# A change to a kernel

A Trainium2 kernel in Tile. Each change is traced through the code before it is run; then its result is given, and at the end why.

## The inputs

From the reference program:

~~~python
D_MODEL = 1024
BATCH = 1
SEQ = 512
DEPTH = 2
N_MIXERS = 2
CHUNK = 64
A_HEADS = 8
A_DK = 128
A_DV = 128
A_CONV = 5
A_W = A_HEADS * A_DK
A_VW = A_HEADS * A_DV
A_CONV_CH = 2 * A_W + A_VW
A_IN = 2 * A_W + 2 * A_VW + 4 * A_HEADS
B_HEADS = 4
B_DK = 128
B_DV = 256
B_RANK = 16
B_TAU = 16.0
B_KW = B_HEADS * B_DK
B_VW = B_HEADS * B_DV
B_IN = 2 * B_KW + 2 * B_VW + 2 * B_RANK
D_FF = 4 * D_MODEL
DEEPNORM_ALPHA = (2 * DEPTH) ** 0.25
DEEPNORM_BETA = (8 * DEPTH) ** -0.25
LN_EPS = 1e-5
RMS_EPS = 1e-6
N_A_LAYERS = (DEPTH + 1) // 2
N_B_LAYERS = DEPTH // 2
kernel_name = "hybrid_gdn_gla_deepnorm_encoder"
F32 = jnp.float32
_drawn_inputs = setup_inputs
def setup_inputs(seed: int = 0) -> dict:
    key = jax.random.key(seed)
    ks = jax.random.split(key, 20)
    nrm = jax.random.normal
    x = nrm(ks[0], (BATCH, SEQ, D_MODEL), F32)
    a_w_in = nrm(ks[1], (N_A_LAYERS, D_MODEL, A_IN), F32) * D_MODEL ** -0.5
    a_conv = nrm(ks[2], (N_A_LAYERS, A_CONV, A_CONV_CH), F32) * A_CONV ** -0.5
    a_alog = jnp.log(jax.random.uniform(ks[3], (N_A_LAYERS, 2, A_HEADS), F32, 1.0, 16.0))
    dt = jnp.exp(jax.random.uniform(ks[4], (N_A_LAYERS, 2, A_HEADS), F32, math.log(1e-3), math.log(1e-1)))
    a_dt_bias = dt + jnp.log(-jnp.expm1(-dt))
    a_norm_g = 1.0 + 0.02 * nrm(ks[5], (N_A_LAYERS, A_DV), F32)
    a_w_out = nrm(ks[6], (N_A_LAYERS, A_VW, D_MODEL), F32) * (A_VW ** -0.5 * DEEPNORM_BETA)
    b_w_in = nrm(ks[7], (N_B_LAYERS, D_MODEL, B_IN), F32) * D_MODEL ** -0.5
    b_gate_w2 = nrm(ks[8], (N_B_LAYERS, 2, B_RANK, B_KW), F32) * B_RANK ** -0.5
    b_gate_b = 0.1 * nrm(ks[9], (N_B_LAYERS, 2, B_KW), F32)
    b_norm_g = 1.0 + 0.02 * nrm(ks[10], (N_B_LAYERS, B_DV), F32)
    b_w_out = nrm(ks[11], (N_B_LAYERS, B_VW, D_MODEL), F32) * (B_VW ** -0.5 * DEEPNORM_BETA)
    ln1_g = 1.0 + 0.02 * nrm(ks[12], (DEPTH, D_MODEL), F32)
    ln1_b = 0.02 * nrm(ks[13], (DEPTH, D_MODEL), F32)
    mlp_w1 = nrm(ks[14], (DEPTH, D_MODEL, D_FF), F32) * D_MODEL ** -0.5
    mlp_w2 = nrm(ks[15], (DEPTH, D_FF, D_MODEL), F32) * (D_FF ** -0.5 * DEEPNORM_BETA)
    ln2_g = 1.0 + 0.02 * nrm(ks[16], (DEPTH, D_MODEL), F32)
    ln2_b = 0.02 * nrm(ks[17], (DEPTH, D_MODEL), F32)
    return {"x": x, "a_w_in": a_w_in, "a_conv": a_conv, "a_alog": a_alog, "a_dt_bias": a_dt_bias,
            "a_norm_g": a_norm_g, "a_w_out": a_w_out, "b_w_in": b_w_in, "b_gate_w2": b_gate_w2,
            "b_gate_b": b_gate_b, "b_norm_g": b_norm_g, "b_w_out": b_w_out, "ln1_g": ln1_g,
            "ln1_b": ln1_b, "mlp_w1": mlp_w1, "mlp_w2": mlp_w2, "ln2_g": ln2_g, "ln2_b": ln2_b}
def setup_inputs(seed=0):
    import zlib
    import numpy as np
    out = dict(_drawn_inputs(seed))
    spreads = {}
    factors = {'a_norm_g': 8.0, 'b_gate_b': 6.308, 'b_norm_g': 8.0}
    for name, (base, spread) in spreads.items():
        noise = np.random.default_rng([zlib.crc32(name.encode()), seed]).standard_normal(out[name].shape)
        drawn = base * np.exp(spread * noise) if base else spread * noise
        out[name] = __import__('jax').numpy.asarray(drawn.astype(out[name].dtype))
    for name, factor in factors.items():
        out[name] = (out[name] * factor).astype(out[name].dtype)
    return out
~~~

## The kernel

This version passes the check below. Parts that the changes do not touch are left out, as marked.

~~~python
import contextlib
import math
import numpy as np
import concourse.bass as bass
from concourse import mybir
from concourse.masks import make_identity
F32 = mybir.dt.float32
F32R = mybir.dt.float32r
BF16 = mybir.dt.bfloat16
F16 = mybir.dt.float16
AF = mybir.ActivationFunctionType
ALU = mybir.AluOpType
AX = mybir.AxisListType
PSUM = bass.MemoryType.PSUM
P = 128
S = 512
D = 1024
KT = D // P
NT = S // P
# ... lines 20 to 23 left out
class Ctx:
    def __init__(self, tc, nc, pools):
        self.tc, self.nc = tc, nc
        self.const, self.big, self.wst, self.whl, self.small = pools
        nc_ = nc
        self.ident = self.const.tile([P, P], F32, name="ident")
        make_identity(nc_, self.ident[:, :])
        self.xth = self.xtl = self.xt = None
# ... lines 32 to 34 left out
    def dma(self, out, in_):
        self.dma_i += 1
        eng = self.nc.sync
        eng.dma_start(out, in_)
# ... lines 39 to 63 left out
            self.psum = {tag: es.enter_context(self.tc.tile_pool(name="ps" + tag, bufs=n, space=PSUM))
                         for tag, n in bufs.items()}
            yield
    def bank(self, shape, dt, name, tag):
        return self.psum[tag].tile(list(shape), dt, name=name, tag=tag)
    def split(self, src, shape, pool=None):
        nc = self.nc
        if pool is None:
            hi = self.whl.tile(shape, F32R, name="wh", tag="wh")
            lo = self.whl.tile(shape, F32R, name="wl", tag="wl")
        else:
            pool, hi, lo, bufs = pool
            hi = pool.tile(shape, F32R, name=hi, tag=hi, bufs=bufs)
            lo = pool.tile(shape, F32R, name=lo, tag=lo, bufs=bufs)
        nc.scalar.copy(hi, src)
        self.low = nc.vector.tensor_tensor(lo, src, hi.bitcast(F32), ALU.subtract)
        return hi, lo
    def wcols(self, w, c0, n=P, pool=None):
        st = self.wst.tile([P, KT, n], F32, name="wst", tag="wst")
        self.dma(st, w[:, c0:c0 + n].rearrange("(k p) n -> p k n", p=P))
        return self.split(st, [P, KT, n], pool)
    def wrows(self, w, r0, c0, pool=None):
        st = self.wst.tile([P, 2, 512], F32, name="wst", tag="wst")
        self.dma(st, w[r0:r0 + 2 * P, c0:c0 + 512].rearrange("(k p) n -> p k n", p=P))
        return self.split(st, [P, 2, 512], pool)
    def mm3(self, ps, ah, al, bh, bl, start, stop, stick=False, **kw):
        mm = self.nc.tensor.matmul
        mm(ps, ah, bh, start=start, stop=False, **kw)
        with self.tc.high_priority() if stick else contextlib.nullcontext():
            mm(ps, ah, bl, start=False, stop=False, **kw)
            mm(ps, al, bh, start=False, stop=stop, **kw)
    def proj_cm(self, w, c0, tag, n=P, name="pj", parts=None):
        wh, wl = parts or self.wcols(w, c0, n)
        ps = self.bank([P, S], F32, name=name, tag=tag)
        for k in range(KT):
            self.mm3(ps[:n, :], wh[:, k, :], wl[:, k, :], self.xth[:, k, :], self.xtl[:, k, :],
                     k == 0, k == KT - 1)
        return ps
    def proj_halves(self, specs, between=None):
        between = between or {}
        out = [self.bank([P, S], F32, name=name, tag=tag) for _, name, tag in specs]
        for hf in range(2):
            sl = slice(hf * 256, hf * 256 + 256)
            for i, (ps, ((wh, wl), _, _)) in enumerate(zip(out, specs)):
                n = wh.shape[-1]
                for k in range(KT):
                    if hf == 0 and (i, k) in between:
                        between[i, k]()
                    self.mm3(ps[:n, sl], wh[:, k, :], wl[:, k, :], self.xth[:, k, sl], self.xtl[:, k, sl],
                             k == 0, k == KT - 1)
        return out
    def new_x(self):
        self.xth = self.big.tile([P, KT, S], F32R, name="xth", tag="xth")
        self.xtl = self.big.tile([P, KT, S], F32R, name="xtl", tag="xtl")
    def xpose(self, t, src, tags=("tp",), qs=(0, 1), warm=None):
        nc = self.nc
        for q in qs:
            ps = self.bank([P, 4, P], F32, name="tp", tag=tags[(2 * t + q) % len(tags)])
            for i in range(4):
                k = 4 * q + i
                nc.tensor.transpose(ps[:, i, :], src[:, k * P:(k + 1) * P], self.ident)
            if warm:
                warm()
            hi = self.xth[:, 4 * q:4 * q + 4, t * P:(t + 1) * P]
            lo = self.xtl[:, 4 * q:4 * q + 4, t * P:(t + 1) * P]
            if self.cols is not None:
# ... lines 130 to 135 left out
            last = nc.scalar.copy(hi, ps)
            nc.vector.tensor_tensor(lo, ps, hi.bitcast(F32), ALU.subtract)
        return last
    def xposes(self, t, *tags):
        src = self.xt[t]
        return [lambda q=q, tag=tag: self.xpose(t, src, (tag,), (q,)) for q, tag in enumerate(tags)]
    def ln_cols(self, t, g, b):
        for i, v in enumerate((g, b)):
            ins = self.nc.gpsimd.dma_start(t[:, i, :], v.rearrange("(k p) -> p k", p=P), allow_slow_non_contiguous=True)
            self.after(ins, self.low)
    def whiten(self, xs):
        nc = self.nc
        st = self.small.tile([P, 2, 6], F32, name="bst", tag="bst1", bufs=3)
# ... lines 149 to 151 left out
        for q in range(2):
            nc.vector.bn_stats(st[:, q, :], xs[q])
        nc.vector.bn_aggr(mv, st)
        self.rsqrt(rstd, mv[:, 1:2], 1, 1.0, LN_EPS)
        nc.vector.scalar_tensor_tensor(nmr, mv[:, 0:1], -1.0, rstd, ALU.mult, ALU.mult)
        for q in range(2):
            nc.scalar.activation(xs[q], xs[q], AF.Identity, scale=rstd[:, 0:1], bias=nmr[:, 0:1])
    def affine(self, t, par):
        for q, x in enumerate(self.xh(t)):
            self.nc.vector.tensor_tensor(x, x, par[q], ALU.mult)
            self.nc.vector.tensor_tensor(x, x, par[2 + q], ALU.add)
    def rsqrt(self, out, x, n, scale, eps):
# ... lines 164 to 167 left out
        if isinstance(eps, float):
            nc.vector.tensor_scalar(v, x, -0.5 * scale, -0.5 * eps, ALU.mult, ALU.add)
        else:
            nc.vector.scalar_tensor_tensor(v, x, -0.5 * scale, eps, ALU.mult, ALU.subtract)
# ... lines 172 to 179 left out
    def load_ln(self, g, b, tile, after=None):
        out = []
        for i in range(4):
            t = tile(i)
            src = (g, b)[i // 2]
            ins = self.nc.gpsimd.dma_start(t, src[512 * (i % 2):512 * (i % 2) + 512].partition_broadcast(P))
# ... lines 186 to 189 left out
    def layernorm(self, z, out, par, last=False, split=1):
        nc = self.nc
        w = 512 // split
        st = self.small.tile([P, 2 * split, 6], F32, name="bst", tag=f"bst{split}", bufs=(4, 3, 2)[split])
        mv = self.small.tile([P, 2], F32, name="bmv", tag="bmv")
        rstd = self.small.tile([P, 1], F32, name="rstd", tag="rstd")
        for i in range(2 * split):
            nc.vector.bn_stats(st[:, i, :], z[i // split][:, i % split * w:i % split * w + w])
        nc.vector.bn_aggr(mv, st)
        self.rsqrt(rstd, mv[:, 1:2], 1, 1.0, LN_EPS)
        for q in range(2):
            nc.vector.scalar_tensor_tensor(out[q], z[q], mv[:, 0:1], par[q], ALU.subtract, ALU.mult)
# ... lines 202 to 209 left out
    def xh(self, t):
        return [self.xt[t][:, 0:512], self.xt[t][:, 512:1024]]
    def out_part(self, w, ks, lhs, z, tag, hf):
        nc = self.nc
        ws = [self.wrows(w, k * P, hf * 512) for k in ks[::2]]
        for t in range(NT):
            ps = self.bank([P, 512], F32, name="oa", tag=tag)
            sl = slice(t * P, (t + 1) * P)
            for i, k in enumerate(ks):
                ah, al = lhs(k, sl)
                wh, wl = ws[i // 2]
                self.mm3(ps, ah, al, wh[:, i % 2, :], wl[:, i % 2, :], i == 0, i == len(ks) - 1)
            nc.vector.scalar_tensor_tensor(z[t][hf], z[t][hf], ALPHA, ps, ALU.mult, ALU.add)
    def out_pieces(self, w, ks, lhs, z, tag, halves=(0, 1), piece=2):
        for hf in halves:
            ws = [self.wrows(w, k * P, hf * 512) for k in ks[::2]]
            for t in range(NT):
                ps = self.bank([P, 512], F32, name="oa", tag=tag)
                sl = slice(t * P, (t + 1) * P)
                for i, k in enumerate(ks):
                    ah, al = lhs(k, sl)
                    wh, wl = ws[i // 2]
# ... lines 232 to 236 left out
    def out_last(self, w, ks, lhs, z, tags, par, homes=None, xtags=("tp",), late=0, room=None):
        nc = self.nc
        homes = iter(homes or [None] * len(ks))
        ws = [[self.wrows(w, k * P, hf * 512, next(homes)) for k in ks[::2]] for hf in range(2)]
        banks = {}
        self.cols = room and (par, room)
        def part(t, hf, js):
            sl = slice(t * P, (t + 1) * P)
# ... lines 245 to 248 left out
            for i in js:
                ah, al = lhs(ks[i], sl)
                wh, wl = ws[hf][i // 2]
# ... lines 252 to 272 left out
def mlp(c, w1, w2, g, b, left, before=None, out=None):
    tc, nc = c.tc, c.nc
    V, A, T = nc.vector, nc.scalar, nc.tensor
    G = 4
# ... lines 277 to 279 left out
    with c.banks(pj=2, X=2, Y=2, Z=2), tc.tile_pool(name="mlp", bufs=2) as pool:
# ... lines 281 to 294 left out
        def load(gi, i, j, after=None):
            for q in range(2):
                load_part(gi, i, j, q, after)
        def load_part(gi, i, j, q, after=None):
# ... lines 299 to 351 left out
        def pairs(op, hs):
            raws, ws = {}, {}
# ... lines 354 to 357 left out
                    raws[n, i] = t = c.wst.tile([P, KT, P], F32, name="wst", tag="wst")
# ... lines 359 to 387 left out
            for n in range(N):
# ... lines 389 to 394 left out
                X = bank()
# ... lines 396 to 430 left out
        def pair(src, where="ah"):
            return c.split(src, [P, HF, HT], pool=ring(where))
        def add(t, hf, ps, op=ALU.add, cs=slice(0, 512)):
            xs = c.xh(t)[hf][:, cs]
# ... lines 435 to 460 left out
        def seconds(hs, tail):
# ... lines 462 to 486 left out
            for m, (gi, i) in enumerate(seq):
                nx = seq[m + 1] if m + 1 < len(seq) else None
                if i == 1:
                    X, Y = banks("X"), banks("Y")
# ... lines 491 to 494 left out
                for u in range(4):
                    q, j = divmod(u, 2)
                    wh, wl = parts[gi, i][q]
                    ah, al = left[gi, i]
                    sl = slice(j * P, (j + 1) * P)
# ... lines 500 to 521 left out
        def last(gi, hs):
            a, ws = {}, {}
            def home(tag, shape):
                if tag == "wst":
                    return c.wst.tile(shape, F32R, name=tag, tag=tag)
                if tag in ("wh", "wl"):
                    return c.whl.tile(shape, F32R, name=tag, tag=tag)
                return pool.tile(shape, F32R, name=tag, tag=tag, bufs={"w2r": 8, "w2h": 3, "w2l": 3, "ah": 2, "al": 2}[tag])
            def two(x, shape, hi, lo):
                hi, lo = home(hi, shape), home(lo, shape)
# ... lines 532 to 560 left out
            def part(ps, t, hf, ks, cs=slice(0, 512)):
                sl = slice(t % 2 * P, t % 2 * P + P)
                for k in ks:
                    wh, wl = ws[4 * hf + k // 2]
# ... lines 565 to 596 left out
        specs = [(c.wcols(w1, f * P, pool=ring("ah") if f == 3 else None), "pj", ("pj", "pj", "X", "X")[f]) for f in range(4)]
# ... lines 598 to 604 left out
        with c.in_order(mybir.EngineType.PE), c.in_order(mybir.EngineType.Pool):
            hs = {0: h}
            tail = last(G - 1, hs)
            units = seconds(hs, tail)
            halves = c.proj_halves(specs, between)
# ... lines 610 to 645 left out
def load_x(c, x, tags, zero):
    c.new_xt()
    c.new_x()
    for t in range(NT):
        c.dma(c.xt[t], x[t * P:(t + 1) * P, :])
    idle = c.bank([P, S], F32, name="idle", tag="pj")
# ... lines 652 to 658 left out
def sel_masks(c, pool, tmp, mark):
# ... lines 660 to 662 left out
    for w in (1, 2, 4, 8, 16, 32, 64, 128):
# ... lines 664 to 667 left out
        if w < P:
            nc.gpsimd.affine_select(out=f, in_=f, compare_op=ALU.is_ge, fill=0.0, base=0,
                                    pattern=[[-w, P // w], [0, w]], channel_multiplier=1)
            nc.gpsimd.affine_select(out=f, in_=f, compare_op=ALU.is_ge, fill=0.0, base=w - 1,
                                    pattern=[[w, P // w], [0, w]], channel_multiplier=-1)
        fl = f.rearrange("p a b -> p (a b)")
        if w != 2:
# ... lines 675 to 677 left out
            else:
                nc.gpsimd.tensor_tensor(prev, fl, prev, ALU.subtract)
# ... lines 680 to 683 left out
B_H, B_DV = 4, 256
class GlaConst:
# ... lines 686 to 688 left out
    def fetch(self, c, pool, gate_b, norm_g):
        nc = c.nc
        self.gb = pool.tile([P, 2, B_H], F32, name="gb", bufs=1)
        ins = nc.gpsimd.dma_start(self.gb, gate_b.rearrange("n (h p) -> p n h", p=P), allow_slow_non_contiguous=True)
        c.after(ins, c.low)
        self.ngb = pool.tile([P, 2, B_H], F32, name="ngb", bufs=1)
        nc.gpsimd.tensor_scalar(self.ngb, self.gb, -1.0, None, ALU.mult)
        self.gcol = pool.tile([P, B_DV // P], F32, name="gcol", bufs=1)
        ins = nc.gpsimd.dma_start(self.gcol, norm_g.rearrange("(i p) -> p i", p=P), allow_slow_non_contiguous=True)
        c.after(ins, c.low)
def gla(c, gc, w_in, gate_w2, w_out, cols):
    tc, nc = c.tc, c.nc
    H = B_H
    with c.banks(ac=2, tp=2, pj=4), tc.tile_pool(name="gla", bufs=2) as pool:
        oth = pool.tile([P, KT, S], F32R, name="oth", tag="oth", bufs=1)
        otl = pool.tile([P, KT, S], F32R, name="otl", tag="otl", bufs=1)
        G3 = 96
        gst = c.wst.tile([P, KT, G3], F32, name="gst", tag="wst")
        base = 2 * H * P + 2 * H * B_DV
        for i in range(3):
            c.dma(gst[:, :, 32 * i:32 * i + 32], w_in[:, base:base + 32].rearrange("(k p) n -> p k n", p=P))
        gwh, gwl = c.split(gst, [P, KT, G3])
        specs = [((gwh, gwl), "gps", "ac")]
        specs += [(c.wcols(w_in, c0), nm, "pj") for c0, nm in ((0, "pjq"), (H * P, "pjk"))]
        with c.in_order(mybir.EngineType.PE):
            gps, *qk0 = c.proj_halves(specs, dict(zip(((2, 0), (2, 4)), c.xposes(NT - 1, "tp", "tp"))))
        low = slice(64, 96)
        gl3 = pool.tile([G3, S], F32R, name="gl3", tag="gl3", bufs=1)
        nc.scalar.copy(gl3, gps[:G3, :])
        nc.vector.tensor_tensor(gl3[low, :], gps[low, :], gl3[low, :].bitcast(F32), ALU.subtract)
        w2f = c.wst.tile([G3, 2, S], F32, name="w2f", tag="wst")
        nc.gpsimd.memset(w2f, 0.0)
        for d in range(2):
            for i in range(3):
                r = 32 * i + 16 * d
                c.dma(w2f[r:r + 16, d, :], gate_w2[d])
        low = slice(32, 64)
        w23 = pool.tile([G3, 2, S], F32R, name="w23", tag="w23", bufs=1)
        nc.scalar.copy(w23, w2f)
        nc.vector.tensor_tensor(w23[low], w2f[low], w23[low].bitcast(F32), ALU.subtract)
        g = (gl3, w23, gc.gb, gc.ngb, gc.gcol)
        heads = [GlaHead(c, pool, h, w_in, g, gc.masks, oth, otl) for h in range(H)]
        z = [c.xh(t) for t in range(NT)]
        lhs = lambda k, sl: (oth[:, k, sl], otl[:, k, sl])
        early = list(range(KT // 2))
        with c.in_order(mybir.EngineType.PE):
            list(heads[0].qk(qk0))
            heads[0].gates(0)
            heads[0].gates(1)
            def stream():
                for h in range(H):
                    yield from heads[h].vr()
                    yield from heads[h + 1].qk() if h + 1 < H else c.out_pieces(w_out, early, lhs, z, "pj")
# ... lines 742 to 763 left out
        return c.out_last(w_out, list(range(KT // 2, KT)), lhs, z, ("pj",), cols,
                          [None, (pool, "v", "sr", 2), (pool, "F", "F", 2), (pool, "v", "sr", 2)], late=2,
                          room=lambda: pool.tile([P, 4, P], F32, name="yt", tag="kh", bufs=2))
class GlaHead:
    def __init__(self, c, pool, h, w_in, consts, masks, oth, otl):
        self.c, self.pool, self.h, self.w_in = c, pool, h, w_in
        self.consts, self.masks, self.oth, self.otl = consts, masks, oth, otl
    def t2(self, name, bufs=2):
        return self.pool.tile([P, S], F32, name=name, tag=name, bufs=bufs)
    def gates(self, d):
        c, h = self.c, self.h
        V, A = c.nc.vector, c.nc.scalar
        gl3, w23, gb, ngb, _ = self.consts
        if d == 0:
            self.F = self.pool.tile([P, 2, S], F32, name="F", tag="F", bufs=2)
        ps = c.bank([P, S], F32, name="lg", tag="tp")
        c.nc.tensor.matmul(ps, w23[:, d, h * P:(h + 1) * P], gl3, start=True, stop=True)
        e = self.t2("ge", 1)
        A.activation(e, ps, AF.Abs, bias=gb[:, d, h:h + 1])
# ... lines 783 to 785 left out
        A.activation(r, ps, AF.Relu, bias=ngb[:, d, h:h + 1], scale=-1.0)
        V.tensor_tensor(r, r, e, ALU.add)
        A.activation(self.F[:, 1 - d, :], r, AF.Exp, scale=-1.0 / 16.0)
    def qk(self, ps=None):
        c, h = self.c, self.h
        A = c.nc.scalar
        self.q, self.k = self.t2("q"), self.t2("k")
        for i, (t, nm) in enumerate(((self.q, "pjq"), (self.k, "pjk"))):
            if ps is None:
                wh, wl = c.wcols(self.w_in, (i * B_H + h) * P)
                bk = c.bank([P, S], F32, name=nm, tag="pj")
                for k in range(KT):
                    c.mm3(bk, wh[:, k, :], wl[:, k, :], c.xth[:, k, :], c.xtl[:, k, :], k == 0, k == KT - 1)
                    if k % 2:
                        if k == KT - 1:
# ... lines 801 to 804 left out
    def keep(self, i, t, ps):
        if i == 0:
            self.c.nc.scalar.mul(t, ps, float(P) ** -0.5)
        else:
            self.c.nc.scalar.copy(t, ps)
    def vr(self):
        c, h, pool = self.c, self.h, self.pool
        A = c.nc.scalar
# ... lines 813 to 816 left out
        ps = None
        for q in range(KT // 2):
            st = c.wst.tile([P, 2, 2 * B_DV], F32, name="wst", tag="wst")
            rows = slice(2 * q * P, 2 * (q + 1) * P)
            for i, c0 in enumerate((v0, r0)):
                c.dma(st[:, :, i * B_DV:(i + 1) * B_DV], self.w_in[rows, c0:c0 + B_DV].rearrange("(k p) n -> p k n", p=P))
            wh, wl = c.split(st, [P, 2, 2 * B_DV])
            if ps is None:
                ps = [c.bank([P, 2 * B_DV], F32, name="pjv", tag="pj") for _ in range(NT)]
            for t in range(NT):
                sl = slice(t * P, (t + 1) * P)
                for j in range(2):
                    k = 2 * q + j
                    c.mm3(ps[t], c.xth[:, k, sl], c.xtl[:, k, sl], wh[:, j, :], wl[:, j, :], k == 0, k == KT - 1)
# ... lines 831 to 836 left out
    def levels(self):
        c, pool, q, k = self.c, self.pool, self.q, self.k
        V, A, T = c.nc.vector, c.nc.scalar, c.nc.tensor
        t2 = self.t2
        F = self.F
        self.E = E = pool.tile([P, 2, S], F32, name="E", tag="E", bufs=1)
# ... lines 843 to 849 left out
        def score(kh, qh):
            ps = c.bank([P, NT, P], F32, name="scp", tag="ac")
            for n in range(NT):
                sl = slice(n * P, (n + 1) * P)
# ... lines 854 to 885 left out
    def states(self, behind, level):
        c, pool, q, k, v, sc = self.c, self.pool, self.q, self.k, self.v, self.sc
        V, A, T = c.nc.vector, c.nc.scalar, c.nc.tensor
        t2 = self.t2
        F, E = self.F, self.E
# ... lines 891 to 926 left out
        for n in (1, 2, 0, 3):
# ... lines 928 to 930 left out
            sl = slice(n * P, (n + 1) * P)
            ops = c.bank([P, B_DV], F32, name="op", tag=("ac", "tp")[n % 2])
            mm = [(sc[:, n, :], v[:, n, :])] + [(qd[d][:, sl], states[d][n]) for d in range(2) if n in states[d]]
# ... lines 934 to 936 left out
            A.copy(o, ops)
# ... lines 938 to 940 left out
    def norm(self):
        c, h = self.c, self.h
        V, A, T = c.nc.vector, c.nc.scalar, c.nc.tensor
# ... lines 944 to 948 left out
        for i in range(2):
            ps = c.bank([P, NT, P], F32, name="otp", tag="tp")
            for n in range(NT):
                T.transpose(ps[:, n, :], self.ob[n][:, i * P:(i + 1) * P], c.ident)
            hi = self.oth[:, 2 * h + i, :].rearrange("p (n t) -> p n t", n=NT)
            lo = self.otl[:, 2 * h + i, :].rearrange("p (n t) -> p n t", n=NT)
            A.mul(hi, ps, gcol[:, i:i + 1])
            V.scalar_tensor_tensor(lo, ps, gcol[:, i:i + 1], hi.bitcast(F32), ALU.mult, ALU.subtract)
A_H = 8
NEG = -1e30
class GdnConst:
    def __init__(self, c, pool, pz, w_in, a_log, dt_bias, conv_w, norm_g, behind):
        self.c, self.pool = c, pool
        nc = c.nc
        G, V = nc.gpsimd, nc.vector
# ... lines 964 to 972 left out
        with c.in_order(mybir.EngineType.Pool):
            self.gates(w_in, a_log, dt_bias, conv_w, norm_g, behind)
            self.masks()
    def tri(self, t, d, strict, keep, drop):
        G = self.c.nc.gpsimd
        first = G.memset(t, keep)
        G.affine_select(out=t, in_=t, compare_op=ALU.is_gt if strict else ALU.is_ge, fill=drop, base=0,
                        pattern=[[1 - 2 * d, P]], channel_multiplier=2 * d - 1)
        return first
    def masks(self):
        c, pool = self.c, self.pool
        G = c.nc.gpsimd
        self.idb = pool.tile([P, P], BF16, name="idb", bufs=1)
        G.tensor_copy(self.idb, c.ident)
        self.idh = pool.tile([P, P], F16, name="idh", bufs=1)
        G.tensor_copy(self.idh, c.ident)
        self.mi = [pool.tile([P, P], BF16, name=f"mi{d}", bufs=1) for d in range(2)]
        for d in range(2):
            t = pool.tile([P, P], F32, name="tri", tag="sn", bufs=10)
            self.tri(t, d, False, 0.0, NEG)
            G.tensor_copy(self.mi[d], t)
        self.nd = pool.tile([P, P], F16, name="nd", bufs=1)
        G.tensor_scalar(self.nd, c.ident, -1.0, 1.0, ALU.mult, ALU.add)
# ... lines 996 to 999 left out
        for w in (4, 8, 16, 32, 64):
            f = pool.tile([P, P], F32, name="blk", tag="sn", bufs=10)
            G.memset(f, 1.0)
            fv = f.rearrange("p (a b) -> p a b", b=w)
            G.affine_select(out=fv, in_=fv, compare_op=ALU.is_ge, fill=0.0, base=0,
                            pattern=[[-w, P // w], [0, w]], channel_multiplier=1)
            G.affine_select(out=fv, in_=fv, compare_op=ALU.is_ge, fill=0.0, base=w - 1,
                            pattern=[[w, P // w], [0, w]], channel_multiplier=-1)
            if w == 4:
                G.tensor_copy(self.same4, f)
                G.tensor_tensor(self.nd4, f, c.ident, ALU.subtract)
            else:
                m = pool.tile([P, NT, P], F16, name=f"off{w // 2}", bufs=1)
                G.tensor_tensor(m, f.unsqueeze(1).to_broadcast([P, NT, P]), prev.unsqueeze(1).to_broadcast([P, NT, P]),
                                ALU.subtract)
                self.off[w // 2] = m
            prev = f
        ic = pool.tile([P, P // 4, 4], F32, name="ic", tag="sn", bufs=10)
        G.tensor_copy(ic, c.ident.rearrange("p (b c) -> p b c", c=4))
        n = P // 4
        while n > 1:
            n //= 2
            G.tensor_tensor(ic[:, :n, :], ic[:, :n, :], ic[:, n:2 * n, :], ALU.add)
        self.ic = pool.tile([P, 4], F16, name="icc", bufs=1)
        G.tensor_copy(self.ic, ic[:, 0, :])
        sf = pool.tile([6, 2, P], F32, name="self", tag="E", bufs=2)
        G.memset(sf, 0.0)
        for s in range(3):
            G.affine_select(out=sf, in_=sf, compare_op=ALU.not_equal, fill=1.0, base=-2 * s,
                            pattern=[[-1, 2], [0, P]], channel_multiplier=1)
        self.sel = pool.tile([6, 2, P], BF16, name="sel", bufs=1)
        G.tensor_copy(self.sel, sf)
    def gates(self, w_in, a_log, dt_bias, conv_w, norm_g, behind):
        c, pool = self.c, self.pool
        nc = c.nc
        G, V = nc.gpsimd, nc.vector
        M = 4 * A_H
        H2 = 2 * A_H
        bia = pool.tile([P, H2], F32, name="bia", bufs=1)
        coef = pool.tile([P, M], F32, name="coef", bufs=1)
        st = c.wst.tile([P, KT, M], F32, name="bst", tag="wst")
        b0 = 4 * A_H * P
        c.dma(st, w_in[:, b0:b0 + M].rearrange("(k p) n -> p k n", p=P))
        cw = pool.tile([120, P], F32, name="cw0", tag="sn", bufs=10)
        c.after(G.dma_start(cw, conv_w.rearrange("k (t p) -> (k t) p", p=P)), c.marks[1])
        G.dma_start(bia, dt_bias.rearrange("d h -> (d h)").partition_broadcast(P))
        G.dma_start(coef[:, H2:], a_log.rearrange("d h -> (d h)").partition_broadcast(P))
        G.dma_start(self.ng, norm_g.unsqueeze(1), allow_slow_non_contiguous=True)
        with c.tc.issue_after(behind.ins):
            wh, wl = c.split(st, [P, KT, M])
            k0 = c.wcols(w_in, A_H * P)
            nc.scalar.activation(coef[:, H2:], coef[:, H2:], AF.Exp)
        V.memset(coef[:, :H2], 1.0)
        c.after(self.tri(self.cum[0], 0, False, 1.0, 0.0), c.low)
        self.tri(self.cum[1], 1, False, 1.0, 0.0)
        def taps():
            ps = c.bank([P, P], F32, name="cwp", tag="tp")
            nc.tensor.transpose(ps[:, :120], cw, c.ident[:120, :120])
            V.tensor_copy(self.cw, ps[:, :120].rearrange("p (k t) -> p k t", k=5))
        with c.in_order(mybir.EngineType.PE):
            ps, self.k0 = c.proj_halves([((wh, wl), "bap", "ch"), (k0, "pjk", "ac")], {(1, 6): taps})
        yr = pool.tile([M, S], F32, name="yr", tag="E", bufs=2)
        nc.scalar.copy(yr, ps[:M, :])
        tps = c.bank([P, NT, P], F32, name="gtp", tag="tp")
        for n in range(NT):
            nc.tensor.transpose(tps[:, n, :M], yr[:, n * P:(n + 1) * P], c.ident[:M, :M])
        def row(name, tag=None, bufs=1):
            return pool.tile([P, NT, M], F32, name=name, tag=tag or name, bufs=bufs)
        def bc(t, n):
            return t.unsqueeze(1).to_broadcast([P, NT, n])
        y = row("gy")
        V.tensor_scalar(y[:, :, 0:H2], tps[:, :, 0:H2], -1.0, None, ALU.mult)
        V.tensor_tensor(y[:, :, H2:M], tps[:, :, H2:M], bc(bia, H2), ALU.add)
        e = row("ge", "on", 2)
        nc.scalar.activation(e, y, AF.Abs)
        nc.scalar.activation(e, e, AF.Exp, scale=-1.0)
        dn = row("gd", "on", 2)
        V.tensor_scalar(dn, e, 2.0, None, ALU.add)
        V.reciprocal(dn, dn)
        V.tensor_tensor(e, e, dn, ALU.mult)
        V.tensor_tensor(dn, e, e, ALU.mult)
        pl = row("gl", "E", 2)
# ... lines 1082 to 1087 left out
        self.last = V.tensor_tensor(y, y, bc(coef, M), ALU.mult)
        self.lnb = y[:, :, 0:H2].rearrange("p n (d h) -> p n d h", d=2)
        gps = c.bank([P, 4, NT, 8], F32, name="gcp", tag="ac")
        for d in range(2):
            src = y[:, :, 16 + 8 * d:24 + 8 * d]
            nc.tensor.matmul(gps[:, d, :, :], self.cum[d], src, start=True, stop=True)
            nc.tensor.matmul(gps[:, 2 + d, :, :], self.ones, src, start=True, stop=True)
        self.gc = pool.tile([P, NT, 2, 8], F32, name="gc", bufs=1)
        self.tot = pool.tile([P, NT, 2, 8], F32, name="tot", bufs=1)
        for d in range(2):
            V.tensor_copy(self.gc[:, :, d, :], gps[:, d, :, :])
            V.tensor_copy(self.tot[:, :, d, :], gps[:, 2 + d, :, :])
        self.egl = pool.tile([P, NT, 2, 8], F32, name="egl", bufs=1)
        nc.scalar.activation(self.egl, self.tot, AF.Exp)
def gdn(c, w_in, conv_w, a_log, dt_bias, norm_g, w_out, ln_g, ln_b, x, gc):
    tc, nc = c.tc, c.nc
    with c.banks(ch=2, pj=3, tp=1, ac=2), tc.tile_pool(name="gdn", bufs=1) as pool:
# ... lines 1105 to 1108 left out
        last = load_x(c, x, ("ac", "ch", "tp"), pz[64])
        g = GdnConst(c, pool, pz, w_in, a_log, dt_bias, conv_w, norm_g, last)
        hi = [c.big.tile([P, 2, S], F32R, name=f"oh{t}", tag=f"xt{t}") for t in range(NT)]
        lo = [pool.tile([P, S], F32R, name="ol", tag="ol", bufs=A_H) for h in range(A_H)]
        heads = [GdnHead(c, pool, g, h, w_in, hi[h // 2][:, h % 2, :], lo[h]) for h in range(A_H)]
        lhs = lambda k, sl: (hi[k // 2][:, k % 2, sl], lo[k][:, sl])
        z = [[None, None] for t in range(NT)]
        early = list(range(6))
        def load_z(hf):
            tl = pool.tile([P, NT, S], F32, name="z", tag="sil", bufs=3)
            for t in range(NT):
                z[t][hf] = tl[:, t, :]
                c.dma(z[t][hf], x[t * P:(t + 1) * P, 512 * hf:512 * hf + 512])
# ... lines 1122 to 1130 left out
        T = 41
# ... lines 1132 to 1143 left out
        while todo:
# ... lines 1145 to 1159 left out
            elif isinstance(step[0], str):
# ... lines 1161 to 1164 left out
        par = c.load_ln(ln_g, ln_b, lambda j: pool.tile([P, S], F32, name="lnp", tag=("ath", "atl", "a4", "Xd")[j]))
        c.new_x()
        c.new_xt()
        return c.out_last(w_out, [6, 7], lhs, z, ("ac", "pj"), par)
class GdnHead:
    def __init__(self, c, pool, g, h, w_in, ohi, olo):
        self.c, self.pool, self.g, self.h, self.w_in, self.ohi, self.olo = c, pool, g, h, w_in, ohi, olo
    def t2(self, name, bufs, dt=F32):
# ... lines 1173 to 1181 left out
    def conv(self, a, ps, ci):
        V, A, g = self.c.nc.vector, self.c.nc.scalar, self.g
        A.mul(a, ps, g.cw[:, 2, ci:ci + 1])
        for k in (0, 1, 3, 4):
            d = k - 2
            lo, hi = max(0, -d), S - max(0, d)
            V.scalar_tensor_tensor(a[:, lo:hi], ps[:, lo + d:hi + d], g.cw[:, k, ci:ci + 1], a[:, lo:hi],
                                   ALU.mult, ALU.add)
    def project(self, done):
        c, pool, g, h = self.c, self.pool, self.g, self.h
        A = c.nc.scalar
# ... lines 1193 to 1197 left out
        for i, ci in enumerate((A_H + h, h, 2 * A_H + h, 3 * A_H + h)):
            if h == 0 and i == 0:
                ps = g.k0
            else:
                wh, wl = c.wcols(self.w_in, ci * P)
                ps = c.bank([P, S], F32, name="pj" + "kqvz"[i], tag="pj")
                for k in range(KT):
                    c.mm3(ps, wh[:, k, :], wl[:, k, :], c.xth[:, k, :], c.xtl[:, k, :], k == 0, k == KT - 1, stick=True)
                    if k < KT - 1:
# ... lines 1207 to 1209 left out
            else:
                A.copy(self.sz, ps)
# ... lines 1212 to 1220 left out
    def rows(self, done):
        c, pool, g, h = self.c, self.pool, self.g, self.h
        V, A, T = c.nc.vector, c.nc.scalar, c.nc.tensor
# ... lines 1224 to 1228 left out
        for i in range(2):
            ps = self.bank("ktp", tag="tp")
            for n in range(NT):
                T.transpose(ps[:, n, :], kq[:, i, n * P:(n + 1) * P], c.ident)
            if i == 0:
                self.kt = self.t2("kt", 3)
                self.mark = A.copy(self.kt, ps)
# ... lines 1236 to 1244 left out
        lk = lnr[:, 0, :].unsqueeze(2).to_broadcast([P, NT, 2])
# ... lines 1246 to 1249 left out
        V.tensor_tensor(r1, rw, rs[:, :, 0:2], ALU.subtract)
        V.tensor_copy(rs[:, :, 2:4], r1)
        V.tensor_tensor(r1, r1, rs[:, :, 2:4], ALU.subtract)
        V.tensor_copy(rs[:, :, 4:6], r1)
        rtp = self.bank("rtp", BF16, tag="tp")
        for n in range(NT):
            T.transpose(rtp[:6, n, :], rs[:, n, :], g.idb)
        self.rt = pool.tile([6, S], BF16, name="rt", tag="rt", bufs=2)
        A.copy(self.rt, rtp[:6, :, :].rearrange("p n i -> p (n i)"))
        V.scalar_tensor_tensor(c0, lk, -0.5, gc, ALU.mult, ALU.subtract)
        V.tensor_tensor(cj, c0, lnb, ALU.add)
        self.heps = c.small.tile([P, NT], F32, name="fq", tag="fq")
        V.tensor_tensor(self.heps, lnr[:, 1, :], lnr[:, 0, :], ALU.subtract)
# ... lines 1263 to 1270 left out
    def solve(self, done):
        c, pool, g, h = self.c, self.pool, self.g, self.h
        V, A, T, G = c.nc.vector, c.nc.scalar, c.nc.tensor, c.nc.gpsimd
# ... lines 1274 to 1284 left out
        V.tensor_tensor(kk4, kk, g.nd4.unsqueeze(1).to_broadcast([P, NT, P]), ALU.mult)
        kks = self.t2("on", 2)
        V.tensor_tensor(kks, kk, g.nd.unsqueeze(1).to_broadcast([P, NT, P]), ALU.mult)
        yield 0.9, 0.3
        eps, self.qd = [], []
        for d in range(2):
            ps = self.bank("ep")
            T.matmul(ps, g.sel[:, d, :], self.rt, start=True, stop=True)
            x = self.t2("qd", 4)
            A.activation(x, ps, AF.Exp)
            V.scalar_tensor_tensor(x, self.kq[:, 1, :].rearrange("p (n i) -> p n i", n=NT), -1.0, x, ALU.mult, ALU.mult)
            self.qd.append(x)
            eps.append(ps)
        yield 0.63, 1.4
        ath, atl = t8("ath", 1), t8("atl", 1)
        a4 = t8("a4", 1)
        dirs = [slice(0, NT), slice(NT, U)]
        ex, at = [], [self.t2("on", 2), kks]
        for d, ps in enumerate(eps):
            T.matmul(ps, g.idb, g.mi[d].unsqueeze(1).to_broadcast([P, NT, P]), start=False, stop=True, skip_group_check=True)
            e = self.t2("E", 2)
            for n in range(NT):
                A.activation(e[:, n, :], ps[:, n, :], AF.Exp, bias=self.cj[:, n, d:d + 1])
            V.tensor_tensor(a4[:, dirs[d], :], e, kk4, ALU.mult)
            ex.append(e)
        for d, e in enumerate(ex):
            V.tensor_tensor(at[d], e, kks, ALU.mult)
            A.copy(ath[:, dirs[d], :], at[d])
        done.add(("a4", h))
        yield 0.45, 6.0
        icb = g.ic.unsqueeze(1).to_broadcast([P, U, 4])
        dc = None
        for it in range(3):
            ps = self.bank("hp", shape=(P, U, 4))
            for u in range(U):
                T.matmul(ps[:, u, :], a4[:, u, :], g.ic if dc is None else dc[:, u, :], start=True, stop=True)
            nd = pool.tile([P, U, 4], F16, name="dc", tag="dc", bufs=2)
            V.tensor_tensor(nd, icb, ps, ALU.subtract)
            dc = nd
# ... lines 1324 to 1326 left out
        V.tensor_tensor(dd.rearrange("p u (b c) -> p u b c", c=4),
                        dc.unsqueeze(2).to_broadcast([P, U, 32, 4]),
                        g.same4.rearrange("p (b c) -> p b c", c=4).unsqueeze(1).to_broadcast([P, U, 32, 4]), ALU.mult)
# ... lines 1330 to 1334 left out
        A.copy(xd, xp)
        def half(t, s, i):
            v = t.rearrange("p (d n) (b two s) -> p d (n b) two s", d=2, two=2, s=s)
# ... lines 1338 to 1341 left out
        def both(m, s):
            v = m.rearrange("p n (b two s) -> p (n b) two s", two=2, s=s)
# ... lines 1344 to 1346 left out
        def cols(t, u, s, i):
            return t[:, u, :].rearrange("p (b two s) -> p b two s", two=2, s=s)[:, :, i ^ (u // NT), :]
        def prod(lhs, rhs, s, i):
            ps = self.bank("lv", shape=(P, U, 64 // s, s))
# ... lines 1351 to 1353 left out
        for s in (4, 8, 16, 32):
            pd = g.pz[s]
            ps = prod(ath, dd, s, 0)
            V.tensor_tensor(half(pd, s, 0), ps, both(g.off[s], s), ALU.mult)
# ... lines 1358 to 1360 left out
            V.tensor_tensor(half(dd, s, 0), half(dd, s, 0), ps, ALU.subtract)
            V.tensor_tensor(half(xd, s, 1), half(xd, s, 1), px, ALU.subtract)
            if s in (8, 16):
                us = dirs[s // 16]
                V.tensor_tensor(atl[:, us, :], at[s // 16], ath[:, us, :], ALU.subtract)
# ... lines 1366 to 1368 left out
        ps = prod(ath, dd, 64, 0)
        for d in range(2):
            A.copy(pd[row(1 - d), dirs[d], row(d)], ps[row(1 - d), d, :, :])
        yield 0.25, 1.2
        ps = prod(xd, pd, 64, 0)
        px = prod(pd, xd, 64, 1)
        V.tensor_tensor(half(dd, 64, 0), half(dd, 64, 0), ps, ALU.subtract)
        V.tensor_tensor(half(xd, 64, 1), half(xd, 64, 1), px, ALU.subtract)
        yield 0.5, 1.3
        rr = t8("a4", 1)
        for d in range(2):
# ... lines 1380 to 1385 left out
            V.scalar_tensor_tensor(rr[:, us, :], ps, -1.0, dd[:, us, :], ALU.mult, ALU.subtract)
# ... lines 1387 to 1408 left out
        ps = self.bank("ktp", tag="tp")
# ... lines 1410 to 1415 left out
    def recur(self, done):
        c, pool, g, h = self.c, self.pool, self.g, self.h
        V, A, T = c.nc.vector, c.nc.scalar, c.nc.tensor
# ... lines 1419 to 1422 left out
        def both(make):
            for d in range(2):
                make(d)
        for step in range(NT):
# ... lines 1427 to 1457 left out
            if step < NT - 1:
# ... lines 1459 to 1462 left out
                for d, n in enumerate(ns):
                    sn = pool.tile([P, P], F32, name="sn", tag="sn", bufs=10)
# ... lines 1465 to 1471 left out
    def attend(self, done):
        yield "recur", self.h
        T, h = self.c.nc.tensor, self.h
        states, vns = self.states, self.vns
        self.op = op = self.bank("op", tag="ch")
        for n in (1, 2, 0, 3):
            mm = [(self.qke[d][:, n, :], vns[d][n]) for d in range(2)]
# ... lines 1479 to 1484 left out
    def finish(self, done):
# ... lines 1486 to 1489 left out
        V, A, T = c.nc.vector, c.nc.scalar, c.nc.tensor
# ... lines 1491 to 1540 left out
~~~

## The check

Each version is built for the chip and then run in the instruction-level simulator with its race detector on. The run must end, and the outputs must be finite and agree with the reference within bounds. A version can fail by a data race, a semaphore race, a deadlock, NaN or inf, wrong values, a read of memory that it has not written, or a refusal by the build. The simulator fills memory that was never written with NaN and refuses most reads of bytes that still belong to an earlier tile. Tile gives a tile its slot at its first write; tiles of one tag take their slots in the order in which the code first writes them, while other ready work may be reordered; a deadlock over slots is found when the kernel is built. The race detector takes semaphore waits and drains, with what follows from them, as order. Queue order serves between TensorE's matmuls and transposes, except in the row-tile case below; on another engine it does not order a compute instruction's write after an earlier compute instruction's read, whatever the distance. It also counts as data races, when nothing orders them, two engines on one PSUM bank and 32-partition quadrant, reads included; two matmuls from different row tiles of one tiling mode into one bank and quadrant; and two Pool instructions in which different Q7 cores both read or both write the same 16 partitions, the cores being counted from each operand's start partition. A wait on an engine's compute instruction covers its earlier compute instructions. Most reads of SBUF or PSUM bytes last written under another tensor's name are refused, padding included.

## Change 1, to the kernel above

~~~diff
--- before.py
+++ after.py
@@ -1301,10 +1301,11 @@
         dirs = [slice(0, NT), slice(NT, U)]
         ex, at = [], [self.t2("on", 2), kks]
         for d, ps in enumerate(eps):
-            T.matmul(ps, g.idb, g.mi[d].unsqueeze(1).to_broadcast([P, NT, P]), start=False, stop=True, skip_group_check=True)
             e = self.t2("E", 2)
             for n in range(NT):
                 A.activation(e[:, n, :], ps[:, n, :], AF.Exp, bias=self.cj[:, n, d:d + 1])
+            G.affine_select(out=e, in_=e, compare_op=ALU.is_ge, fill=0.0, base=0,
+                            pattern=[[0, NT], [1 - 2 * d, P]], channel_multiplier=2 * d - 1)
             V.tensor_tensor(a4[:, dirs[d], :], e, kk4, ALU.mult)
             ex.append(e)
         for d, e in enumerate(ex):
~~~

### Trace

1. The diff has one hunk, inside `solve`, in the loop over `eps`.
 - Removed: the TensorE matmul that adds `g.mi[d]` (through the identity `g.idb`) onto the bank `ps` of "ep", with `start=False`.
 - Kept: `e = self.t2("E", 2)` and the four `AF.Exp` activations with bias `self.cj`.
 - Added: a Pool `affine_select` in place on `e`, SBUF, pattern `[[0, NT], [1 - 2 * d, P]]`, fill 0.0, before the product into `a4`.

2. Does the PSUM group stay whole without the second matmul? `T.matmul(ps, g.sel[:, d, :], self.rt, start=True, stop=True)` opens and closes its own group. The first `A.activation(x, ps, AF.Exp)` already reads that unmasked value. The removed matmul also had to wait for that read; that wait goes with it, and nothing else wrote `ps` there. Both remaining ScalarE users only read. Closed.

3. Is the mask the same? `tri(t, d, False, 0.0, NEG)` uses `is_ge`, base 0, pattern `[[1 - 2 * d, P]]`, multiplier `2 * d - 1`. For d=0 the value is i - p, so i >= p keeps 0 and i < p takes -1e30. For d=1 it is p - i, so i <= p is kept. The matmul with the identity gives `mi[d]` with partition p and column i, repeated over n by `to_broadcast`. The new select gives i - p for d=0 and p - i for d=1, with step 0 over n=0..3. At n=0, 1 and 3 the kept entries agree, the diagonal included. Orientation is right.

4. Is the operand legal? The Trainium skill's PSUM page says GpSimd cannot touch PSUM. `e` comes from `self.t2("E", 2)`, whose body is left out, but tag "E" is also used by `pool.tile(... tag="E", bufs=2)` in SBUF, and `G` is bound by `V, A, T, G = c.nc.vector, c.nc.scalar, c.nc.tensor, c.nc.gpsimd`. The pattern covers 4 x 128 elements, as `e` does. Step 0 patterns stand in `masks` too. Legal.

5. Is there a race or a slot cycle? The writes of `e[:, n, :]` for n=0..3 are on ScalarE, the select is on Pool, and the product on VectorE. Tile tracks the tile's RAW and WAW dependences and emits the waits. In place, each Q7 core reads and writes its own 16 partitions, from the same start partition. Two "E" tiles are written, d=0 then d=1, into two slots, as before; Pool waits only on the activations. No new tile is made. Closed.

6. What does `Exp` see in the masked half? Before, the -1e30 was in the argument, so the result was 0. Now the argument is the row value at i plus `cj` at p. From `V.scalar_tensor_tensor(c0, lk, -0.5, gc, ALU.mult, ALU.subtract)`, `c0` is -0.5*lk - gc, and `cj` adds `lnb`. The lines building `rw` are left out, but its use as decay `qd` implies that it carries +gc at i. The argument is thus about gc_i - gc_p plus modest norm and beta terms.

7. How large is gc_i - gc_p? `gc` is a cumulative sum over one 128-row tile through `self.cum[d]`, of minus exp(a_log) times a softplus. exp(a_log) is uniform on 1..16, and softplus of the bias is 1e-3..1e-1, log-uniform. The projection has about unit variance, so the mean step is near 1.6 * A * dt for small dt. For d=0, masked i < p gives a positive difference, largest at i=0, p=127. With A=12, dt=0.06: 12 * 0.06 * 1.6 * 127 is about 146. fp32 exp overflows above about 88.7. A typical head with A=8, dt=0.01 gives about 16, which is finite.

8. Does any of the 16 direction-head pairs cross it? A * dt above roughly 0.45 is needed. Over the two distributions that has probability about 0.13 per pair, so for 16 pairs near 0.9 that at least one crosses; four tiles per pair add a little. Inf in `e` before the select is then likely. For d=1 the mirrored half behaves alike.

9. Does the select remove it? A true select writes 0.0 over the inf, and then `e * kk4` and `e * kks` are finite. Kept entries have non-positive decay differences as before. If only outputs were inspected, the values would agree. But the check counts inf on the way, and the ScalarE write into `e` comes before the Pool instruction.

10. Weighing: mask geometry, engine legality, ordering and slots all close. The single fault is the exponent taken before masking, which overflows for strongly decaying heads. It is met at the `Exp` activation of such a head. The remaining doubt is whether the drawn gates reach 88 and whether a transient inf is caught. The forecast is an inf on the way; otherwise the version passes.

Verdict before the run: it produces NaN or inf (chance of passing: 27 in 100).

### Result

The version produced NaN or inf.

~~~text
NonfiniteError: dt.float32@ep_4322_set:[[512, 128], [1, 128]]_acted has 446 nonfinite elements, 2.72216796875%
~~~

## Trying a fix

Step 10 found this, on the arithmetic of steps 6 to 8: `Exp` runs before the mask. The message names `ep` under `acted`; its [512, 128], [1, 128] pattern is one `ps[:, n, :]` slice of 16384 elements, and 446 of them are 2.722%.

~~~diff
--- before.py
+++ after.py
@@ -1304,7 +1304,8 @@
             e = self.t2("E", 2)
             for n in range(NT):
-                A.activation(e[:, n, :], ps[:, n, :], AF.Exp, bias=self.cj[:, n, d:d + 1])
-            G.affine_select(out=e, in_=e, compare_op=ALU.is_ge, fill=0.0, base=0,
+                A.activation(e[:, n, :], ps[:, n, :], AF.Identity, bias=self.cj[:, n, d:d + 1])
+            G.affine_select(out=e, in_=e, compare_op=ALU.is_ge, fill=NEG, base=0,
                             pattern=[[0, NT], [1 - 2 * d, P]], channel_multiplier=2 * d - 1)
+            A.activation(e, e, AF.Exp)
             V.tensor_tensor(a4[:, dirs[d], :], e, kk4, ALU.mult)
             ex.append(e)
~~~

`Identity` only adds `cj`, so the masked exponents stay finite. Pool replaces them by `NEG`, and `Exp` then gives 0 there and the former values in the kept triangle. The cost is a ScalarE to Pool to ScalarE chain on one "E" tile, with no new tile or bank. Tile orders it by the tile's dependences. What remains is a changed schedule meeting a left-out ordering rule, or a fault that the early stop hid; both look unlikely. Chance of passing: 88 in 100.

The patched version passed the check.

The patched version passed in the simulator; it was not run on a chip. The pass shows that `Exp` stays finite with the mask before it and that the outputs are within bounds; it does not show bit-equality with the "former values". The patch cures the fault and keeps the Pool select. It gives up the bias fused into `Exp` for one more ScalarE pass, which now waits on Pool. A cap on `ps` plus `cj` before `Exp`, with fill 0.0, is another place, not run.

## Why change 1 failed

An additive mask protects an exponential only while it is in the argument. The removed matmul put `NEG` there before `e` was written, so these lines never took the exponential of a masked decay difference. The check asks for finite values and stopped at the `Exp` write, before the select could act.

Whether a chip would suffer is not settled: a true select would discard the inf, but this was not run.

The trace in hindsight. The forecast was right, by the right cause. Steps 6 to 9 decided it, and the numbers recount: 12 * 0.06 * 1.6 * 127 = 146.3 against 88.7, and 0.13 per pair gives 0.89 over 16.

The result settles two open doubts: the drawn gates do cross the limit, and an inf that would be masked afterwards is caught where it is written. Step 6 inferred from `qd` that the row holds +gc, since the lines that build `rw` are left out. The softplus and the minus sign in step 7 also rest on lines that are left out, those before `self.last = V.tensor_tensor(y, y, bc(coef, M), ALU.mult)`. Step 9's "the values would agree" remains not run. The patched version bears out steps 3 to 5 in the simulator: the same pattern and multiplier on Pool, in place on `e`, passed with the select moved before `Exp`.

To carry over. When a mask moves from before an exponential to after it, bound the exponent's argument in the masked half with the drawn decays; later zeroing does not hide an inf from the check on the `Exp` activation's own result.
